# A change to a kernel

A Trainium2 kernel in raw Bass. Each change is traced through the code before it is run; then its result is given, and at the end why.

## The inputs

From the reference program:

~~~python
D_MODEL = 1024
BATCH = 1
SEQ = 256
DEPTH = 1
DEC_BATCH = 8
DEC_SEQ = 8
PAST_LEN = 2048
PAGE_SIZE = 128
SSD_INNER = 2 * D_MODEL
SSD_HEAD_DIM = 64
SSD_HEADS = SSD_INNER // SSD_HEAD_DIM
SSD_STATE = 128
SSD_GROUPS = 4
SSD_HPG = SSD_HEADS // SSD_GROUPS
CONV_K = 4
CONV_DIM = SSD_INNER + 2 * SSD_GROUPS * SSD_STATE
SSD_CHUNK = 128
GLA_HEADS = 4
GLA_KEY_DIM = D_MODEL // 2
GLA_VAL_DIM = D_MODEL
GLA_DK = GLA_KEY_DIM // GLA_HEADS
GLA_DV = GLA_VAL_DIM // GLA_HEADS
GLA_GATE_RANK = 16
GLA_TAU = 16.0
GLA_CHUNK = 64
N_EXPERTS = 16
N_EXPERT_GROUPS = 4
EXPERTS_PER_GROUP = N_EXPERTS // N_EXPERT_GROUPS
TOP_K = 2
EXPERT_FF = D_MODEL // 2
EPS = 1e-6
IN_SIZES = (SSD_INNER, CONV_DIM, SSD_HEADS, GLA_KEY_DIM, GLA_KEY_DIM, GLA_VAL_DIM, GLA_VAL_DIM,
            GLA_GATE_RANK, D_MODEL, D_MODEL)
IN_DIM = sum(IN_SIZES)
IN_OFFSETS = tuple(int(o) for o in np.cumsum(IN_SIZES)[:-1])
kernel_name = "hybrid_ssd_gla_moe_adaln_step"
~~~

The reference program's inputs, by name, type and shape:

~~~text
x_prompt: float32 [1, 256, 1024]
x_sample: float32 [8, 8, 1024]
c_prompt: float32 [1, 1024]
c_sample: float32 [8, 1024]
state_conv: float32 [1, 8, 3, 3072]
state_ssm: float32 [1, 8, 32, 64, 128]
state_gla: float32 [1, 8, 4, 128, 256]
w_ada: float32 [1, 1024, 6144]
b_ada: float32 [1, 6144]
norm1_w: float32 [1, 1024]
w_in: float32 [1, 1024, 10288]
conv_w: float32 [1, 4, 3072]
conv_b: float32 [1, 3072]
dt_bias: float32 [1, 32]
a_log: float32 [1, 32]
d_skip: float32 [1, 32]
ssd_norm_w: float32 [1, 2048]
w_ssd_br: float32 [1, 2048, 1024]
gla_gate_up: float32 [1, 16, 512]
gla_gate_b: float32 [1, 512]
gla_norm_w: float32 [1, 256]
w_gla_br: float32 [1, 1024, 1024]
merge_b: float32 [1, 2048]
w_out: float32 [1, 1024, 1024]
norm2_w: float32 [1, 1024]
w_router: float32 [1024, 16]
router_bias: float32 [16]
w_exp_gate: float32 [1, 16, 1024, 512]
w_exp_up: float32 [1, 16, 1024, 512]
w_exp_down: float32 [1, 16, 512, 1024]
final_norm_w: float32 [1024]
~~~

## The kernel

This version passes the check below. Parts that the changes do not touch are left out, as marked.

~~~python
from contextlib import ExitStack
import numpy as np
import concourse.bass as bass
from concourse import mybir
ALU = mybir.AluOpType
ACT = mybir.ActivationFunctionType
AX = mybir.AxisListType
F32 = mybir.dt.float32
U8 = mybir.dt.uint8
P = 128
D = 1024
KT = D // P
NP_, NS, ST = 256, 8, 8
NSAMP = NS * ST
T = NP_ + NSAMP
NSEQ = 1 + NS
HEADS, HD, NSTATE, GROUPS = 32, 64, 128, 4
PAIRS = HEADS // 2
PPG = PAIRS // GROUPS
GH, GDK, GDV = 4, 128, 256
RANK = 16
CONVK = 4
NX, NBC = 16, 8
# ... lines 24 to 30 stand in the diff
NEG = -3.0e38
LEVELS = [1, 256, 128, 64, 32, 16, 8, 4, 2]
NL = len(LEVELS)
MASKED = LEVELS[2:]
EXTW = CONVK - 1 + NP_ + NS * (CONVK - 1 + ST)
S0 = CONVK - 1 + NP_
SW = CONVK - 1 + ST
V_ADA, V_N1, V_N2, V_FIN, V_CB, V_SSDN, V_MRG = 0, 48, 56, 64, 72, 96, 112
# ... lines 39 to 45 stand in the diff
    def w_in(col, tiles):
        return [("in", col + 256 * i) for i in range(tiles // 2)]
    out = [("ada", c) for c in range(8)]
    out += w_in(W_Q, 4) + w_in(W_K, 4) + w_in(W_V, 8)
    p2 = w_in(W_R, 8) + w_in(W_B, 4) + w_in(W_C, 4) + w_in(W_X, 16)
    for i, c in enumerate(p2):
# ... lines 52 to 65 left out
C_SSD = C_GLA + 4
C_OUT = C_SSD + 8
C_MOE = C_OUT + 4
# ... lines 69 to 74 stand in the diff
    with ctx:
        def sb(name, shape, dt=F32):
            return ctx.enter_context(nc.sbuf_tensor(name, shape, dt))
        def sem(name):
            return ctx.enter_context(nc.semaphore(name))
        ring = sb("ring", [P, R, CH])
        cst = sb("cst", [P, NC])
# ... lines 82 to 84 left out
        hF = sb("hF", [P, KT, T])
        regA = sb("regA", [P, 5632])
# ... lines 87 to 90 left out
        oF = sb("oF", [P, KT, T])
        rF = sb("rF", [P, KT, T])
        bcF = sb("bcF", [P, NBC, T])
        xsF = sb("xsF", [P, NX, T])
# ... lines 95 to 107 left out
        G = sb("G", [P, 9900])
# ... lines 109 to 111 left out
            def take(self, *dims, part=P):
                n = int(np.prod(dims))
                a = self.region[0:part, self.at:self.at + n]
                self.at += n
                assert self.at <= self.width, (self.at, self.width)
                if len(dims) == 2:
                    a = a.rearrange("p (a b) -> p a b", a=dims[0])
                if len(dims) == 3:
                    a = a.rearrange("p (a b c) -> p a b c", a=dims[0], b=dims[1])
                return a
# ... lines 122 to 164 left out
        moe = Carve(G, 9900)
        gbF = moe.take(KT, T)
        rs4 = moe.take(GROUPS, T)
        sgt = moe.take(4, T)
        actF = moe.take(2, 4, T)
        combF = moe.take(T)
        scr = moe.take(3, E)
        bi = moe.take(12, 4)
        pair = moe.take(12, 6)
        gsc = moe.take(3, 4)
        geq = moe.take(3, 4)
        gone = moe.take(3, 4)
        mx = moe.take(3, 1)
        mx2 = moe.take(3, 1)
        mb = moe.take(3, E)
# ... lines 180 to 190 stand in the diff
        def ps(name):
            return ctx.enter_context(nc.psum_tensor(name, [P, 512], F32))
        pj = [ps("pjA"), ps("pjB")]
        b = [ps(f"bank{i}") for i in range(6)]
        ident = cst[:, C_ID:C_ID + P]
        upper = cst[:, C_U:C_U + P]
        after = cst[:, C_R:C_R + P]
        ones = cst[:, C_ONE:C_ONE + P]
        cmask = cst[:, C_CM:C_CM + T]
        dmask = cst[:, C_DM:C_DM + T]
        reset = cst[:, C_RS:C_RS + T]
        upper_s = cst[0:NSAMP, C_US:C_US + NSAMP]
        after_s = cst[0:NSAMP, C_RSS:C_RSS + NSAMP]
# ... lines 204 to 209 stand in the diff
        s_ready = [sem(f"s_ready{i}") for i in range(R)]
        s_ld0 = sem("s_ld0")
        s_ld1 = sem("s_ld1")
# ... lines 213 to 297 left out
        s_rtv = sem("s_rtv")
        s_ctr = sem("s_ctr")
        s_ctc = sem("s_ctc")
        s_cbb = sem("s_cbb")
        s_cbx = sem("s_cbx")
        s_sg = sem("s_sg")
        s_au = sem("s_au")
        s_ac = sem("s_ac")
# ... lines 306 to 312 stand in the diff
            def __init__(self, eng, s, at=0):
                self.eng, self.s, self.n = eng, s, at
            def __call__(self, ins):
                ins.then_inc(self.s, 1)
                self.n += 1
            def wait(self):
                self.eng.wait_ge(self.s, self.n)
# ... lines 320 to 332 left out
        def tile_done(eng, g):
            i, half = tile_chunk(g)
            eng.wait_ge(s_used if half else s_first, i + 1)
        @block.sync
        def _(sp):
            def load(i):
                if i >= R:
                    sp.wait_ge(s_used, i - R + 1)
                sp.dma_start(ring[:, i % R, :], d["w"][i]).then_inc(s_ready[i % R], 16)
            def gla_in(hd):
                if hd:
                    sp.wait_ge(s_o, hd)
                    sp.wait_ge(s_gsa, 8 * hd)
                sp.dma_start(sgi, d["sg"][hd]).then_inc(s_sgi, 16)
            def gla_out(hd, bp):
                sp.wait_ge(s_gsa, 8 * hd + 2 * bp + 2)
                sp.dma_start(d["sg_new"][hd, :, 2 * bp:2 * bp + 2], sgo[:, bp % 2]).then_inc(s_sgo[bp % 2], 16)
# ... lines 350 to 360 left out
            def ssd_out(q):
                sp.wait_ge(s_sa, 2 * q + 2)
                sp.dma_start(d["ss_new"][q], so[:, q % 2]).then_inc(s_sout[q % 2], 16)
                sp.wait_ge(s_pfc, q + 1)
                sp.dma_start(d["ssm_p"][q], fin2[:, q % 2]).then_inc(s_pf_out[q % 2], 16)
# ... lines 366 to 387 left out
            nxt = C_P3 + LEAD
            for q in range(PAIRS):
                while nxt <= C_P3 + 3 * q // 4 + R - 1 and nxt < C_MOE:
                    load(nxt)
                    nxt += 1
                ssd_out(q)
                if q + 2 < PAIRS:
                    ssd_in(q + 2)
            while nxt < C_GLA + 2:
                load(nxt)
# ... lines 398 to 405 stand in the diff
            sp.wait_ge(s_out, 16 * 2)
            sp.wait_ge(s_pst, 16 * GH)
            for i in range(2):
                sp.wait_ge(s_sout[i], 16 * (PAIRS // 2))
                sp.wait_ge(s_pf_out[i], 16 * (PAIRS // 2))
                sp.wait_ge(s_sgo[i], 16 * 8)
        @block.tensor
        def _(pe):
            def chunk(i):
                pe.wait_ge(s_ready[i % R], 16 * (i // R + 1))
                return w8(i)
            def proj(g, rhs=None):
                i, half = tile_chunk(g)
# ... lines 419 to 424 left out
                mm.then_inc(s_used if half else s_first, 1)
            def ada(i, c):
                w = chunk(i)
                for half in range(2):
# ... lines 429 to 432 left out
                    mm.then_inc(s_used if half else s_first, 1)
# ... lines 434 to 551 left out
            def b_turn(t):
                c0, c1, rows = TT[t]
# ... lines 554 to 616 left out
            for q in range(PAIRS):
# ... lines 618 to 643 left out
                x_, xd = xdt[:, q % 2], xdd[:, q % 2]
# ... lines 645 to 693 left out
            def tile(w, half, src, k0, first, last):
# ... lines 695 to 697 left out
                mm.then_inc(s_used if half else s_first, 1)
            pe.wait_ge(s_ev, 80)
            pe.wait_ge(s_onv, 14)
            for c in range(4):
                w = chunk(C_GLA + c)
                for half in range(2):
                    if c:
                        pe.wait_ge(s_mxv, 2 * c + half - 1)
                    tile(w, half, oF, 0, True, True)
            pe.wait_ge(s_ynv, 21)
            for c in range(4):
                for h in range(2):
                    w = chunk(C_SSD + 2 * c + h)
                    for half in range(2):
                        if h == 0:
                            pe.wait_ge(s_mxv, 8 + 2 * (2 * c + half - 2) + 1 if c else 7 + half)
                        tile(w, half, xsF, h * KT, h == 0, h == 1)
            pe.wait_ge(s_mxv, 24)
            for c in range(4):
                w = chunk(C_OUT + c)
                for half in range(2):
                    if c:
                        pe.wait_ge(s_mxv, 24 + 3 * (2 * c + half - 2) + 2)
                    tile(w, half, gbF, 0, True, True)
            norm_sums(2, hF)
            pe.wait_ge(s_h, 2)
            for t, (c0, c1, rows) in enumerate(TT):
                for k in range(KT):
# ... lines 726 to 778 stand in the diff
        def level_of(j):
            hd, lv = divmod(j, NL)
            size = LEVELS[lv]
# ... lines 782 to 785 left out
        def _(act):
            for dst, src in ((cst[:, :], "cst"), (oF[:, :, :], "x"), (scF[:, :, :], "c"), (vec[:, :], "vec"),
                             (lvw[:, :], "lvm")):
                act.dma_start(dst, d[src]).then_inc(s_ld0, 16)
            for dst, src in ((cvs[:, :, :], d["cvs"]), (wdt[:, :, :], d["wdt"]), (wgl[:, :, :], d["wgl"]),
# ... lines 791 to 793 left out
                act.dma_start(dst, src).then_inc(s_ld1, 16)
            act.wait_ge(s_ld0, 16 * 5)
            act.activation(scF[:, :, :], scF[:, :, :], ACT.Silu).then_inc(s_silc, 1)
# ... lines 797 to 803 left out
            act.activation(glr[:, :], b[1][0:RANK, 0:T], ACT.Copy).then_inc(s_glrc, 1)
            def evac(g):
                tile_done(act, g)
                src = pj[g % 2][:, 0:T]
                if g < 4:
                    act.activation(qF[:, g, :], src, ACT.Copy, scale=float(GDK) ** -0.5).then_inc(s_ev, 1)
                elif g < 8:
                    act.activation(kF[:, g - 4, :], src, ACT.Copy).then_inc(s_ev, 1)
# ... lines 812 to 850 left out
            for s in range(N2):
# ... lines 852 to 899 left out
                if 25 <= s < 28:
                    t = s - 25
                    rows = TT[t][2]
# ... lines 903 to 909 left out
            for q in range(PAIRS):
# ... lines 911 to 916 left out
                act.activation(eb, b[1][:, T:512], ACT.Copy).then_inc(s_ebc, 1)
# ... lines 918 to 928 left out
                act.activation(fin2[:, q % 2, :], b[2][:, T:T + P], ACT.Copy).then_inc(s_pfc, 1)
                for t in afterwards:
                    evac(48 + t)
            for g in range(GROUPS):
                act.activation(zF[:, 4 * g:4 * g + 4, :], zF[:, 4 * g:4 * g + 4, :], ACT.Silu).then_inc(s_sil, 1)
# ... lines 934 to 937 left out
            for t in range(8):
                evac(72 + t)
                if t < GROUPS:
                    act.wait_ge(s_ysm, t + 1)
                    act.activation(zF[:, 4 * t:4 * t + 4, :], xsF[:, 4 * t:4 * t + 4, :], ACT.Square).then_inc(s_ysq, 1)
# ... lines 943 to 948 left out
            act.wait_ge(s_rtp, 1)
            act.wait_ge(s_set, 5)
# ... lines 951 to 971 stand in the diff
                for j in (2 * s, 2 * s + 1):
                    if j < NL * GH and j % NL:
# ... lines 974 to 1008 left out
                if s == 22:
                    pool.wait_ge(s_dtv, 4)
                    pool.tensor_tensor(dtm[0:NSAMP], dta[0:NSAMP, 2:3, :].to_broadcast([NSAMP, NS, HEADS]),
                                       seqm.unsqueeze(2).to_broadcast([NSAMP, NS, HEADS]), ALU.mult).then_inc(s_dtm, 1)
            for q in range(PAIRS):
                g = q // PPG
                if q % PPG == 0:
# ... lines 1016 to 1028 left out
                    pool.tensor_tensor(bm[0:NSAMP], bT[0:NSAMP, 2:3, g * P:g * P + P].to_broadcast([NSAMP, NS, P]),
                                       seqm.unsqueeze(2).to_broadcast([NSAMP, NS, P]), ALU.mult).then_inc(s_bm, 1)
                x_ = xdt[:, q % 2]
                o_ = xdd[:, q % 2]
# ... lines 1033 to 1038 left out
                pool.tensor_tensor(byhead(o_[:, 0:2]), byhead(x_[:, 0:2]),
                                   wdec[:, 0:2, hs].unsqueeze(3).to_broadcast([P, 2, 2, HD]), ALU.mult).then_inc(s_xdd, 1)
                pool.tensor_tensor(byhead(o_[:, 2:3]), byhead(x_[:, 0:1]),
                                   wdec[:, 2:3, hs].unsqueeze(3).to_broadcast([P, 1, 2, HD]), ALU.mult).then_inc(s_xdd, 1)
                pool.tensor_tensor(byhead(o_[0:NSAMP, 3:4]), byhead(x_[0:NSAMP, 2:3]),
                                   wdec[0:NSAMP, 3:4, hs].unsqueeze(3).to_broadcast([NSAMP, 1, 2, HD]),
                                   ALU.mult).then_inc(s_xdd, 1)
                pool.wait_ge(s_sin[q % 2], 16 * (q // 2 + 1))
                if q >= 2:
# ... lines 1048 to 1058 stand in the diff
            if g == 0:
                for i in range(2):
                    dve.memset(cbm[64:P, i, NP_:T], 0.0)
            dve.tensor_tensor(o_[:, 0:NP_], b[3][:, 0:NP_], cmask[:, 0:NP_], ALU.mult).then_inc(s_cbc, 1)
            dve.tensor_tensor(o_[0:NSAMP, NP_:T], b[3][0:NSAMP, NP_:T], cmask[0:NSAMP, NP_:T], ALU.mult).then_inc(s_cbc, 1)
            dve.tensor_copy(o_[:, T:T + P], b[3][:, T:T + P]).then_inc(s_cbc, 1)
        @block.vector
        def _(dve):
# ... lines 1067 to 1071 left out
            def norm(n, src, scale_add=None):
                dve.tensor_tensor(hF[:, :, :], src, src, ALU.mult).then_inc(s_nsq, 1)
                dve.wait_ge(s_nss, n)
                dve.tensor_scalar(rst[:, :], b[0][:, 0:T], 1.0 / D, EPS, ALU.mult, ALU.add).then_inc(s_nvar, 1)
                dve.wait_ge(s_nsd, n)
                nv(dve.reciprocal(rst[:, :], rst[:, :]))
                nv.wait()
            def modulate(shift, scale, w):
                nv(dve.scalar_tensor_tensor(modA[:, :, :], mod[:, scale:scale + 8, :], 1.0,
                                            vec[:, w:w + 8].unsqueeze(2).to_broadcast([P, KT, NSEQ]), ALU.add, ALU.mult))
                nv.wait()
# ... lines 1083 to 1087 left out
                nv.wait()
                dve.tensor_tensor(hs, hs, mod[:, shift:shift + 8, 1:].unsqueeze(3).to_broadcast([P, KT, NS, ST]),
                                  ALU.add).then_inc(s_h, 1)
# ... lines 1091 to 1093 left out
            dve.wait_ge(s_used, 8)
# ... lines 1095 to 1125 left out
            def merge(j):
# ... lines 1127 to 1142 left out
                ins = dve.copy_predicated(a[:, 0:NP_], m[:, 0:NP_], bank[:, 0:NP_])
                if size <= ST:
                    ins = dve.copy_predicated(a[0:NSAMP, NP_:T], m[0:NSAMP, NP_:T], bank[0:NSAMP, NP_:T])
# ... lines 1146 to 1157 left out
            def conv(ct):
                c = chan(ct)
                row = ext[:, ct % 2, :]
                dst = bcF[:, ct, :] if ct < 8 else xsF[:, ct - 8, :]
# ... lines 1162 to 1255 left out
            for hd in range(GH):
                for v in range(2):
                    o_ = oF[:, 2 * hd + v, :]
# ... lines 1259 to 1262 left out
            for q in range(PAIRS):
# ... lines 1264 to 1303 left out
                for half in range(2):
                    dve.wait_ge(s_sn, 2 * q + half + 1)
                    bank = b[5] if half == 0 else b[3]
                    o_ = so[:, q % 2, 4 * half:4 * half + 4]
# ... lines 1308 to 1342 left out
            def residual(src, base, t, chain, tmp):
# ... lines 1344 to 1348 left out
                chain.wait()
                chain(dve.tensor_tensor(seqs(x_), seqs(x_), seqs(tmp), ALU.add))
            for t in range(8):
                dve.wait_ge(s_used if t % 2 else s_first, C_OUT + t // 2 + 1)
                residual(pj[t % 2], 16, t, mv, rs4[:, t % 2, :])
            mv.wait()
# ... lines 1355 to 1358 left out
            rt = Chain(dve, s_rtv)
            def step(ins):
                rt(ins)
                rt.wait()
# ... lines 1363 to 1368 left out
            def flat(a):
                return a.rearrange("p a b -> p (a b)")
            bie = flat(bi).rearrange("p (a b) -> p a b", a=3)
            dve.wait_ge(s_rta, 2)
            st.wait()
# ... lines 1374 to 1377 left out
            step(dve.tensor_reduce(flat(gsc).unsqueeze(2), pair, AX.X, ALU.max))
            first_largest(gone, gsc, EG, prio4, geq)
            mb4 = flat(mb).rearrange("p (a b) -> p a b", a=12)
            step(dve.tensor_tensor(mb4, bi, flat(gone).unsqueeze(2).to_broadcast([P, 12, EPG]), ALU.mult))
            step(dve.tensor_scalar(gone, gone, 1.0, -NEG, ALU.subtract, ALU.mult))
            step(dve.tensor_tensor(mb4, mb4, flat(gone).unsqueeze(2).to_broadcast([P, 12, EPG]), ALU.add))
# ... lines 1384 to 1415 stand in the diff
            norm(3, x2)
            for t in range(8):
                dve.scalar_tensor_tensor(hF[:, t, :], x2[:, t, :], vec[:, V_FIN + t:V_FIN + t + 1], rst[:, :],
                                         ALU.mult, ALU.mult).then_inc(s_f, 1)
def constants():
    c = np.zeros((P, NC), np.float32)
# ... lines 1422 to 1433 left out
    r = np.ones(T, np.float32)
# ... lines 1435 to 1437 left out
    c[:NSAMP, C_US:C_US + NSAMP] = us
    c[:NSAMP, C_RSS:C_RSS + NSAMP] = same & (s[:, None] > s[None, :])
# ... lines 1440 to 1445 stand in the diff
        m[:, n, 0:P] = m[:, n, P:2 * P] = blk
        if size <= ST:
            m[:NSAMP, n, NP_:T] = blk[:NSAMP, :NSAMP]
    return c, m.reshape(P, -1).view(np.int32)
def kernel(**inputs):
# ... lines 1451 to 1481 left out
    ds = np.repeat(a["d_skip"][0].reshape(PAIRS, 2), HD, axis=1)
# ... lines 1483 to 1486 left out
    cst, lvm = constants()
# ... lines 1488 to 1498 left out
    outs = {
        "y": (P, KT, T), "conv_new": (P, NCONV, NSEQ * 3), "ssm_p": (PAIRS, NSTATE, P), "gla_p": (GH, GDK, GDV),
        "ss_new": (PAIRS, NSTATE, NS, P), "sg_new": (GH, GDK, NS, GDV),
    }
    nc = _bacc.Bacc("TRN2", target_bir_lowering=False, num_devices=1)
    arrays = {f"in_{k}": np.ascontiguousarray(v) for k, v in arrays.items()}
# ... lines 1505 to 1510 stand in the diff
    y = o["y"].transpose(2, 1, 0).reshape(T, D)
    cv = o["conv_new"].transpose(2, 1, 0).reshape(NSEQ, 3, NCONV * P)
    sp = o["ssm_p"].transpose(0, 2, 1).reshape(1, 1, HEADS, HD, NSTATE)
    ss = o["ss_new"].transpose(2, 0, 3, 1).reshape(1, NS, HEADS, HD, NSTATE)
    sg = o["sg_new"].transpose(2, 0, 1, 3)[None]
    outs_ = (y[None, :NP_], y[NP_:].reshape(NS, ST, D), cv[None, :1], sp, o["gla_p"][None, None], cv[None, 1:], ss, sg)
    return tuple(np.ascontiguousarray(v) for v in outs_)
~~~

## The check

Each version is built for the chip and then run in the instruction-level simulator with its race detector on. The run must end, and the outputs must be finite and agree with the reference within bounds. A version can fail by a data race, a semaphore race, a deadlock, NaN or inf, wrong values, a read of memory that it has not written, or a refusal by the build. The simulator fills memory that was never written with NaN and refuses most reads of bytes that still belong to an earlier tile. The race detector takes semaphore waits and drains, with what follows from them, as order. Queue order serves between TensorE's matmuls and transposes, except in the row-tile case below; on another engine it does not order a compute instruction's write after an earlier compute instruction's read, whatever the distance. It also counts as data races, when nothing orders them, two engines on one PSUM bank and 32-partition quadrant, reads included; two matmuls from different row tiles of one tiling mode into one bank and quadrant; and two Pool instructions in which different Q7 cores both read or both write the same 16 partitions, the cores being counted from each operand's start partition. A wait on an engine's compute instruction covers its earlier compute instructions. Most reads of SBUF or PSUM bytes last written under another tensor's name are refused, padding included.

## Change 1, to the kernel above

~~~diff
--- before.py
+++ after.py
@@ -24,7 +24,10 @@
 NCONV = NX + NBC
 E, EG, EPG, FF = 16, 4, 4, 512
 EPS = 1e-6
-ROUTER_STEPS = 29
+ROUTER_OS = 25
+TOP = 2
+CAP = 64
+XROWS = TOP * T
 TAU = 16.0
 R = 6
 CH = 2048
@@ -39,7 +42,8 @@
 V_CW, V_GB, V_GN, V_DS = 128, 224, 228, 230
 NV = V_DS + PAIRS
 C_ID, C_U, C_R, C_ONE, C_CM, C_DM, C_RS, C_US, C_RSS, C_SEQ, C_PR = 0, 128, 256, 384, 512, 832, 1152, 1472, 1536, 1600, 1608
-NC = C_PR + 16 + 4
+C_YR = C_PR + 16 + 4
+NC = C_YR + 16
 W_Z, W_X, W_B, W_C, W_DT, W_Q, W_K, W_V, W_R, W_GLR, W_GA, W_GB = (
     0, 2048, 4096, 4608, 5120, 5152, 5664, 6176, 7200, 8224, 8240, 9264)
 def weight_order():
@@ -69,6 +73,9 @@
 N_CHUNK = len(ORDER)
 F_SLOT = [5, 9, 14, 18]
 N2 = 32
+DISPATCH_META = 5
+DISPATCH_STEPS = 13
+assert N_CHUNK - C_MOE == 6 * E and R == 6 and XROWS % P == 0
 LEAD = R - 2
 def build(nc, d):
     ctx = ExitStack()
@@ -180,11 +187,30 @@
         eq = moe.take(3, E)
         o1 = moe.take(3, E)
         o2 = moe.take(3, E)
-        comb = moe.take(3, E)
+        os_ = moe.take(3, E)
+        pos = moe.take(3, 3 * E)
+        comb = pos[:, 2]
+        picks = moe.take(3, 3 * E)
+        sel = moe.take(TOP, 9)
+        cnt = moe.take(E)
+        cin = moe.take(E)
+        mf = moe.take(E + 1)
+        meta = sb("meta", [P, E + 1], mybir.dt.int32)
+        idx = sb("idx", [P, TOP, 6], mybir.dt.uint32)
         wr = sb("wr", [P, KT, E])
         rb = sb("rb", [P, E])
         combB = xsF
         yacc = rF
+        hT = regA[:, 2560:5632].rearrange("p (a c) -> p a c", a=3)
+        xsf = xsF[:, :, :].rearrange("p k t -> p (k t)")
+        xe = xsf[:, 0:2048].rearrange("p (b c) -> p b c", b=2)
+        yE = xsf[:, 2048:4096].rearrange("p (b c) -> p b c", b=2)
+        y2 = xsf[:, 0:3072].rearrange("p (a c) -> p a c", a=3)
+        off = oF[:, :, :].rearrange("p k t -> p (k t)")
+        heF = off[:, 0:2 * KT * CAP].rearrange("p (b k c) -> p b k c", b=2, k=KT)
+        bcf = bcF[:, :, :].rearrange("p k t -> p (k t)")
+        sgE = bcf[:, 0:8 * CAP].rearrange("p (b c) -> p b c", b=2)
+        actE = bcf[:, 8 * CAP:16 * CAP].rearrange("p (b c) -> p b c", b=2)
         x2 = zF[:, 0:KT, :]
         osq = regA[:, 0:KT * T].rearrange("p (k t) -> p k t", t=T)
         rsg = gF
@@ -204,6 +230,7 @@
         seqm = cst[0:NSAMP, C_SEQ:C_SEQ + NS]
         prio16 = cst[:, C_PR:C_PR + 16]
         prio4 = cst[:, C_PR + 16:C_PR + 20]
+        yrow = cst[:, C_YR:C_YR + E]
         TT = [(0, P, P), (P, 2 * P, P), (NP_, T, NSAMP)]
         s_first = sem("s_first")
         s_used = sem("s_used")
@@ -306,7 +333,40 @@
         s_dn = sem("s_dn")
         s_ya = sem("s_ya")
         s_f = sem("s_f")
+        s_ht = sem("s_ht")
+        s_htc = sem("s_htc")
+        s_rank = sem("s_rank")
+        s_dsp = sem("s_dsp")
+        s_pad = sem("s_pad")
+        s_xd = sem("s_xd")
+        s_xe = [sem("s_xe0"), sem("s_xe1")]
+        s_xt2 = sem("s_xt2")
+        s_hea = sem("s_hea")
+        s_hev = sem("s_hev")
+        s_esg = sem("s_esg")
+        s_eac = sem("s_eac")
+        s_eya = sem("s_eya")
+        s_eyv = sem("s_eyv")
+        s_yd = [sem("s_yd0"), sem("s_yd1")]
+        s_y12 = [sem("s_y12a"), sem("s_y12b"), sem("s_y12c")]
+        s_cmb = sem("s_cmb")
+        s_yt = sem("s_yt")
+        s_ytc = sem("s_ytc")
         block = ctx.enter_context(nc.Block())
+        last_peel = E // 2 - 1
+        def few(eng):
+            eng.wait_ge(s_dsp, DISPATCH_META)
+            return eng.value_load(meta[0:1, E:E + 1], min_val=0, max_val=T) <= CAP
+        def expert_pairs(eng, body):
+            body(0, True, False)
+            with eng.Fori(1, last_peel) as i:
+                body(i, False, False)
+            body(last_peel, False, True)
+        def expert_slot(j):
+            return (C_MOE + j) % R
+        def expert_chunk(eng, e, j):
+            eng.wait_ge(s_ready[expert_slot(j)], 16 * e + 16 * ((C_MOE + j) // R + 1))
+            return ring[:, expert_slot(j), :]
         def w8(i):
             return ring[:, i % R, :].rearrange("p (k c) -> p k c", k=8)
         class Chain:
@@ -398,8 +458,37 @@
                 nxt += 1
             sp.wait_ge(s_yss, GROUPS)
             sp.dma_start(x2, d["x"]).then_inc(s_x, 16)
-            for i in range(nxt, N_CHUNK):
+            for i in range(nxt, C_MOE + R):
                 load(i)
+            def next_expert(e, j):
+                sp.wait_ge(s_used, 6 * e + (C_MOE + j + 1))
+                sp.dma_start(ring[:, expert_slot(j), :], d["w"][6 * e + (C_MOE + R + j)]).then_inc(
+                    s_ready[expert_slot(j)], 16)
+            def tokens_in(e, v):
+                at = sp.value_load(meta[0:1, bass.ds(e, 1)], min_val=0, max_val=XROWS)
+                sp.dma_start(xe[0:CAP, v], d["xd"][bass.ds(at, CAP), :]).then_inc(s_xe[v], 16)
+            sp.wait_ge(s_pad, 16)
+            sp.wait_ge(s_xd, 16 * 6)
+            with sp.If(few(sp)):
+                for v in range(2):
+                    tokens_in(v, v)
+                def two(i, first, last):
+                    for v in range(2):
+                        e = 2 * i + v
+                        if not last:
+                            sp.wait_ge(s_xt2, e + 1)
+                            tokens_in(e + 2, v)
+                        if not (last and v):
+                            for j in range(6):
+                                next_expert(e, j)
+                        sp.wait_ge(s_eya, e + 1)
+                        sp.wait_ge(s_eyv, e + 1)
+                        sp.dma_start(d["yd"][e], yE[0:CAP, v]).then_inc(s_yd[v], 16)
+                expert_pairs(sp, two)
+            with sp.Else():
+                with sp.Fori(0, E - 1) as e:
+                    for j in range(6):
+                        next_expert(e, j)
             sp.dma_start(d["conv_new"], ncv[:, :, :]).then_inc(s_out, 16)
             sp.wait_ge(s_f, KT)
             sp.dma_start(d["y"], hF[:, :, :]).then_inc(s_out, 16)
@@ -726,53 +815,115 @@
                     mm = pe.matmul(b[1][0:rows, t * E:(t + 1) * E], hF[:, k, c0:c1], wr[:, k, :],
                                    start=(k == 0), stop=(k == KT - 1))
             mm.then_inc(s_rtp, 1)
-            pe.wait_ge(s_rtv, ROUTER_STEPS)
             for t, (c0, c1, rows) in enumerate(TT):
-                mm = pe.transpose(b[2][0:E, c0:c1], comb[0:rows, t, :], ident[0:rows, 0:rows])
-            mm.then_inc(s_ctr, 1)
-            pe.wait_ge(s_ctc, 1)
-            for e in range(E):
-                if e >= 2:
-                    pe.wait_ge(s_cbx, e - 1)
-                pe.matmul(b[4 + e % 2][:, 0:T], ident[0:E, e:e + 1].to_broadcast([E, P]), combF[0:E, :],
-                          start=True, stop=True).then_inc(s_cbb, 1)
-            for e in range(E):
-                i0 = C_MOE + 6 * e
-                for part, (base, done) in enumerate(((0, lambda n: (s_sg, n)), (2, lambda n: (s_au, n)))):
-                    for f in range(4):
-                        n = 4 * e + f
-                        i = i0 + 2 * part + f // 2
-                        w = chunk(i) if f % 2 == 0 else w8(i)
+                for half in range(2):
+                    n = 2 * t + half
+                    if n >= 4:
+                        pe.wait_ge(s_htc, n - 3)
+                    for k in range(4):
+                        mm = pe.transpose(b[2 + n % 4][0:rows, k * P:k * P + P], hF[:, 4 * half + k, c0:c1], ident)
+                    mm.then_inc(s_ht, 1)
+            pe.wait_ge(s_rtv, ROUTER_OS)
+            for t, rows in enumerate((P, P, NSAMP)):
+                for u in range(t):
+                    pe.matmul(b[1][:, 64 + t * E:64 + t * E + E], ones, os_[:, u, :], start=(u == 0), stop=False)
+                pe.matmul(b[1][:, 64 + t * E:64 + t * E + E], upper[0:rows, :], os_[0:rows, t, :],
+                          start=(t == 0), stop=True)
+            for u, rows in enumerate((P, P, NSAMP)):
+                mm = pe.matmul(b[1][:, 64 + 3 * E:64 + 4 * E], ones[0:rows, :], os_[0:rows, u, :],
+                               start=(u == 0), stop=(u == 2))
+            mm.then_inc(s_rank, 1)
+            def turn_tokens(i, v):
+                pe.wait_ge(s_xe[v], 16 * i + 16)
+                for k in range(KT):
+                    mm = pe.transpose(b[k // 4][:, (k % 4) * CAP:(k % 4 + 1) * CAP], xe[0:CAP, v, k * P:k * P + P],
+                                      ident[0:CAP, 0:CAP])
+                mm.then_inc(s_xt2, 1)
+            with pe.If(few(pe)):
+                pe.wait_ge(s_htc, 6)
+                turn_tokens(0, 0)
+                def two(i, first, last):
+                    for v in range(2):
+                        e = 2 * i + v
+                        pe.wait_ge(s_hea, e + 1)
+                        pe.wait_ge(s_hev, e + 1)
+                        for part, used in ((0, s_esg), (1, s_eac)):
+                            if not first:
+                                pe.wait_ge(used, e - 1)
+                            for f in range(4):
+                                if f % 2 == 0:
+                                    w = expert_chunk(pe, e, 2 * part + f // 2).rearrange("p (k c) -> p k c", k=8)
+                                for k in range(KT):
+                                    mm = pe.matmul(b[2 + 2 * part + v][:, f * CAP:(f + 1) * CAP],
+                                                   w[:, k, (f % 2) * P:(f % 2) * P + P], heF[:, v, k, :],
+                                                   start=(k == 0), stop=(k == KT - 1))
+                                if f % 2:
+                                    mm.then_inc(s_used, 1)
+                        if not (last and v):
+                            turn_tokens(i + v, 1 - v)
+                        pe.wait_ge(s_eac, e + 1)
+                        for c in range(2):
+                            w = expert_chunk(pe, e, 4 + c).rearrange("p (k c) -> p k c", k=4)
+                            if not (first and v == 0):
+                                pe.wait_ge(s_eyv if c else s_eya, e)
+                            for k in range(4):
+                                mm = pe.matmul(pj[c][0:CAP, :], actE[:, v, k * CAP:(k + 1) * CAP], w[:, k, :],
+                                               start=(k == 0), stop=(k == 3))
+                            mm.then_inc(s_used, 1)
+                expert_pairs(pe, two)
+                for t, (c0, c1, rows) in enumerate(TT):
+                    pe.wait_ge(s_cmb, 2 * t + 2)
+                    for half in range(2):
+                        n = 2 * t + half
                         if n >= 2:
-                            pe.wait_ge(*done(n - 1))
-                        for k in range(KT):
-                            mm = pe.matmul(b[base + n % 2][:, 0:T], w[:, k, (f % 2) * P:(f % 2) * P + P], hF[:, k, :],
-                                           start=(k == 0), stop=(k == KT - 1))
-                        mm.then_inc(s_used if f % 2 else s_first, 1)
-                for c in range(2):
-                    i = i0 + 4 + c
-                    pe.wait_ge(s_ready[i % R], 16 * (i // R + 1))
-                    wd = ring[:, i % R, :].rearrange("p (k c) -> p k c", k=4)
-                    for t in range(4):
-                        n = 8 * e + 4 * c + t
-                        if n >= 2:
-                            pe.wait_ge(s_ya, n - 1)
+                            pe.wait_ge(s_ytc, n - 1)
                         for k in range(4):
-                            if n == 8 * e:
-                                pe.wait_ge(s_ac, 4 * e + k + 1)
-                            mm = pe.matmul(pj[n % 2][:, 0:T], wd[:, k, t * P:t * P + P], actF[:, e % 2, k, :],
-                                           start=(k == 0), stop=(k == 3))
-                        mm.then_inc(s_first if t == 0 else s_used if t == 3 else s_dn, 1)
+                            at = (4 * half + k) * P
+                            mm = pe.transpose(b[n % 2][:, k * P:k * P + rows], hT[0:rows, t, at:at + P],
+                                              ident[0:rows, 0:rows])
+                        mm.then_inc(s_yt, 1)
+            with pe.Else():
+                pe.wait_ge(s_htc, 6)
+                for t, (c0, c1, rows) in enumerate(TT):
+                    mm = pe.transpose(b[2][0:E, c0:c1], comb[0:rows, t * E:(t + 1) * E], ident[0:rows, 0:rows])
+                mm.then_inc(s_ctr, 1)
+                pe.wait_ge(s_ctc, 1)
+                for e in range(E):
+                    if e >= 2:
+                        pe.wait_ge(s_cbx, e - 1)
+                    pe.matmul(b[4 + e % 2][:, 0:T], ident[0:E, e:e + 1].to_broadcast([E, P]), combF[0:E, :],
+                              start=True, stop=True).then_inc(s_cbb, 1)
+                def two(i, first, last):
+                    for v in range(2):
+                        e = 2 * i + v
+                        for part, used in ((0, s_sg), (1, s_au)):
+                            for f in range(4):
+                                if f % 2 == 0:
+                                    w = expert_chunk(pe, e, 2 * part + f // 2).rearrange("p (k c) -> p k c", k=8)
+                                if not (first and v == 0 and f < 2):
+                                    pe.wait_ge(used, 4 * e + f - 1)
+                                for k in range(KT):
+                                    mm = pe.matmul(b[2 * part + f % 2][:, 0:T], w[:, k, (f % 2) * P:(f % 2) * P + P],
+                                                   hF[:, k, :], start=(k == 0), stop=(k == KT - 1))
+                                mm.then_inc(s_used if f % 2 else s_first, 1)
+                        for c in range(2):
+                            w = expert_chunk(pe, e, 4 + c).rearrange("p (k c) -> p k c", k=4)
+                            for t in range(4):
+                                if not (first and v == 0 and c == 0 and t < 2):
+                                    pe.wait_ge(s_ya, 8 * e + (4 * c + t - 1))
+                                for k in range(4):
+                                    if c == 0 and t == 0:
+                                        pe.wait_ge(s_ac, 4 * e + (k + 1))
+                                    mm = pe.matmul(pj[t % 2][:, 0:T], w[:, k, t * P:t * P + P], actF[:, v, k, :],
+                                                   start=(k == 0), stop=(k == 3))
+                                mm.then_inc(s_dn, 1) if t < 3 else mm.then_inc(s_used, 1)
+                expert_pairs(pe, two)
             norm_sums(3, hF)
-        def down_done(eng, n):
-            e, t = divmod(n, 8)
-            i = C_MOE + 6 * e + 4 + t // 4
-            if t % 4 == 0:
-                eng.wait_ge(s_first, i + 1)
-            elif t % 4 == 3:
-                eng.wait_ge(s_used, i + 1)
+        def down_done(eng, e, c, t):
+            if t < 3:
+                eng.wait_ge(s_dn, 6 * e + (3 * c + t + 1))
             else:
-                eng.wait_ge(s_dn, 4 * e + 2 * (t // 4) + t % 4)
+                eng.wait_ge(s_used, 6 * e + (C_MOE + 5 + c))
         def halves(a, n, size):
             v = a[:, 0:n].rearrange("p (b s) -> p b s", s=size)
             return v[:, :, 0:size // 2], v[:, :, size // 2:size], v
@@ -951,21 +1102,62 @@
             act.activation(scr[:, 0:2, :], b[1][:, 0:2 * E].rearrange("p (a b) -> p a b", a=2),
                            ACT.Sigmoid).then_inc(s_rta, 1)
             act.activation(scr[0:NSAMP, 2, :], b[1][0:NSAMP, 2 * E:3 * E], ACT.Sigmoid).then_inc(s_rta, 1)
-            act.wait_ge(s_ctr, 1)
-            act.activation(combF[0:E, :], b[2][0:E, 0:T], ACT.Copy).then_inc(s_ctc, 1)
-            for e in range(E):
-                act.wait_ge(s_cbb, e + 1)
-                act.activation(combB[:, e, :], b[4 + e % 2][:, 0:T], ACT.Copy).then_inc(s_cbx, 1)
-            for n in range(4 * E):
-                e, f = divmod(n, 4)
-                i = C_MOE + 6 * e + f // 2
-                act.wait_ge(s_used if f % 2 else s_first, i + 1)
-                if n >= 4:
-                    act.wait_ge(s_au, n - 3)
-                act.activation(sgt[:, n % 4, :], b[n % 2][:, 0:T], ACT.Silu).then_inc(s_sg, 1)
+            for n in range(6):
+                t, half = divmod(n, 2)
+                rows = TT[t][2]
+                act.wait_ge(s_ht, n + 1)
+                act.activation(hT[0:rows, t, half * 512:half * 512 + 512], b[2 + n % 4][0:rows, :],
+                               ACT.Copy).then_inc(s_htc, 1)
+            with act.If(few(act)):
+                def first_half(e, v):
+                    act.wait_ge(s_xt2, e + 1)
+                    act.activation(heF[:, v, 0:4, :], b[0][:, 0:4 * CAP].rearrange("p (k c) -> p k c", k=4),
+                                   ACT.Copy).then_inc(s_hea, 1)
+                first_half(0, 0)
+                def two(i, first, last):
+                    for v in range(2):
+                        e = 2 * i + v
+                        act.wait_ge(s_used, 6 * e + (C_MOE + 2))
+                        if not first:
+                            act.wait_ge(s_eac, e - 1)
+                        act.activation(sgE[:, v, :], b[2 + v][:, 0:4 * CAP], ACT.Silu).then_inc(s_esg, 1)
+                        if not (last and v):
+                            first_half(e + 1, 1 - v)
+                        act.wait_ge(s_used, 6 * e + (C_MOE + 5))
+                        if not first:
+                            act.wait_ge(s_yd[v], 16 * i)
+                        act.activation(yE[0:CAP, v, 0:512], pj[0][0:CAP, :], ACT.Copy).then_inc(s_eya, 1)
+                expert_pairs(act, two)
+                for n in range(6):
+                    t, half = divmod(n, 2)
+                    c0, c1, rows = TT[t]
+                    act.wait_ge(s_yt, n + 1)
+                    act.activation(yacc[:, 4 * half:4 * half + 4, c0:c1],
+                                   b[n % 2][:, :].rearrange("p (k c) -> p k c", k=4)[:, :, 0:rows],
+                                   ACT.Copy).then_inc(s_ytc, 1)
+            with act.Else():
+                act.wait_ge(s_ctr, 1)
+                act.activation(combF[0:E, :], b[2][0:E, 0:T], ACT.Copy).then_inc(s_ctc, 1)
+                for e in range(E):
+                    act.wait_ge(s_cbb, e + 1)
+                    act.activation(combB[:, e, :], b[4 + e % 2][:, 0:T], ACT.Copy).then_inc(s_cbx, 1)
+                def two(i, first, last):
+                    for v in range(2):
+                        e = 2 * i + v
+                        for f in range(4):
+                            if f % 2:
+                                act.wait_ge(s_used, 6 * e + (C_MOE + f // 2 + 1))
+                            else:
+                                act.wait_ge(s_first, 4 * e + (C_MOE + f // 2 + 1))
+                            if not (first and v == 0):
+                                act.wait_ge(s_au, 4 * e + (f - 3))
+                            act.activation(sgt[:, f, :], b[f % 2][:, 0:T], ACT.Silu).then_inc(s_sg, 1)
+                expert_pairs(act, two)
             root(3)
         @block.gpsimd
         def _(pool):
+            pool.dma_start(d["xd"][XROWS:XROWS + CAP, :], d["w"][0][0:CAP // 2].rearrange("p (a c) -> (p a) c", a=2)
+                           ).then_inc(s_pad, 16)
             pool.wait_ge(s_ld1, 16 * 8)
             pool.wait_ge(s_ld0, 16 * 5)
             for s in range(N2 + 1):
@@ -1048,11 +1240,33 @@
                     pool.wait_ge(s_sout[q % 2], 16 * (q // 2))
                 pool.tensor_tensor(byhead(so[:, q % 2]), byhead(sn[:, q % 2]),
                                    EB[:, :, hs].unsqueeze(3).to_broadcast([P, NS, 2, HD]), ALU.mult).then_inc(s_sm, 1)
-            pool.wait_ge(s_cbx, E)
-            for n in range(4 * E):
-                e, f = divmod(n, 4)
-                pool.wait_ge(s_au, n + 1)
-                pool.tensor_tensor(actF[:, e % 2, f, :], actF[:, e % 2, f, :], combB[:, e, :], ALU.mult).then_inc(s_ac, 1)
+            pool.wait_ge(s_dsp, DISPATCH_STEPS)
+            pool.wait_ge(s_htc, 6)
+            for t, (c0, c1, rows) in enumerate(TT):
+                for j in range(TOP):
+                    pool.indirect_dma_start(out=d["xd"][:, :],
+                                            out_offset=bass.IndirectOffsetOnAxis(ap=idx[0:rows, j, t:t + 1], axis=0),
+                                            in_=hT[0:rows, t, :], in_offset=None).then_inc(s_xd, 16)
+            with pool.If(few(pool)):
+                for v in range(2):
+                    pool.wait_ge(s_yd[v], 16 * (E // 2))
+                pool.wait_ge(s_xd, 16 * 6)
+                for t, (c0, c1, rows) in enumerate(TT):
+                    for j, dst in enumerate((hT, y2)):
+                        pool.indirect_dma_start(out=dst[0:rows, t, :], out_offset=None,
+                                                in_=d["yd"].rearrange("e r c -> (e r) c"),
+                                                in_offset=bass.IndirectOffsetOnAxis(ap=idx[0:rows, j, 3 + t:4 + t], axis=0)
+                                                ).then_inc(s_y12[t], 16)
+            with pool.Else():
+                pool.wait_ge(s_cbx, E)
+                def two(i, first, last):
+                    for v in range(2):
+                        e = 2 * i + v
+                        for f in range(4):
+                            pool.wait_ge(s_au, 4 * e + (f + 1))
+                            pool.tensor_tensor(actF[:, v, f, :], actF[:, v, f, :], combB[:, bass.ds(e, 1), :].rearrange("p a t -> p (a t)"),
+                                               ALU.mult).then_inc(s_ac, 1)
+                expert_pairs(pool, two)
         def masked_cb(dve, g):
             dve.wait_ge(s_cb, g + 1)
             o_ = cbm[:, g % 2, :]
@@ -1384,32 +1598,85 @@
             first_largest(o1, mb, E, prio16, eq)
             step(dve.scalar_tensor_tensor(mb, o1, NEG, mb, ALU.mult, ALU.add))
             first_largest(o2, mb, E, prio16, eq)
-            step(dve.tensor_tensor(o1, o1, o2, ALU.add))
-            step(dve.tensor_tensor(o1, o1, scr, ALU.mult))
-            step(dve.tensor_reduce(mx, o1, AX.X, ALU.add))
+            step(dve.tensor_tensor(os_, o1, o2, ALU.add))
+            assert rt.n == ROUTER_OS, rt.n
+            step(dve.tensor_tensor(mb, os_, scr, ALU.mult))
+            step(dve.tensor_reduce(mx, mb, AX.X, ALU.add))
             step(dve.reciprocal(mx, mx))
-            rt(dve.tensor_tensor(comb, o1, mx.to_broadcast([P, 3, E]), ALU.mult))
-            assert rt.n == ROUTER_STEPS, rt.n
-            for e in range(E):
-                for f in range(4):
-                    n = 4 * e + f
-                    i = C_MOE + 6 * e + 2 + f // 2
-                    if e >= 2:
-                        dve.wait_ge(s_used, C_MOE + 6 * (e - 1))
-                    dve.wait_ge(s_sg, n + 1)
-                    dve.wait_ge(s_used if f % 2 else s_first, i + 1)
-                    dve.tensor_tensor(actF[:, e % 2, f, :], sgt[:, n % 4, :], b[2 + n % 2][:, 0:T],
-                                      ALU.mult).then_inc(s_au, 1)
-                for t in range(8):
-                    n = 8 * e + t
-                    down_done(dve, n)
-                    if e == 0:
-                        dve.tensor_copy(yacc[:, t, :], pj[n % 2][:, 0:T]).then_inc(s_ya, 1)
-                    else:
-                        if t == 0:
-                            dve.wait_ge(s_ya, n)
-                        dve.tensor_tensor(yacc[:, t, :], yacc[:, t, :], pj[n % 2][:, 0:T], ALU.add).then_inc(s_ya, 1)
-            dve.wait_ge(s_ya, 8 * E)
+            step(dve.tensor_tensor(comb.rearrange("p (a b) -> p a b", a=3), mb, mx.to_broadcast([P, 3, E]), ALU.mult))
+            ds_ = Chain(dve, s_dsp)
+            def dstep(ins):
+                ds_(ins)
+                ds_.wait()
+            dve.wait_ge(s_rank, 1)
+            ranks = b[1][:, 64:64 + 3 * E].rearrange("p (a b) -> p a b", a=3)
+            dstep(dve.tensor_copy(cnt, b[1][:, 64 + 3 * E:64 + 4 * E]))
+            dstep(dve.tensor_tensor_scan(cin, ones[:, 0:E], cnt, 0.0, ALU.mult, ALU.add))
+            dstep(dve.tensor_tensor(mf[:, 0:E], cin, cnt, ALU.subtract))
+            dstep(dve.tensor_reduce(mf[:, E:E + 1], cnt, AX.X, ALU.max))
+            dstep(dve.tensor_copy(meta[:, :], mf))
+            assert ds_.n == DISPATCH_META, ds_.n
+            for n, first_row in ((0, mf[:, 0:E]), (1, yrow)):
+                dstep(dve.tensor_tensor(pos[:, n].rearrange("p (a b) -> p a b", a=3), ranks,
+                                        first_row.unsqueeze(1).to_broadcast([P, 3, E]), ALU.add))
+            for j, o_ in enumerate((o1, o2)):
+                dstep(dve.tensor_tensor(picks, pos, flat(o_).unsqueeze(1).to_broadcast([P, 3, 3 * E]), ALU.mult))
+                dstep(dve.tensor_reduce(sel[:, j, :].unsqueeze(2),
+                                        picks.rearrange("p a (b c) -> p (a b) c", b=3), AX.X, ALU.add))
+            dstep(dve.tensor_scalar(sel[:, :, 0:6], sel[:, :, 0:6], -1.0, None, ALU.add))
+            dstep(dve.tensor_copy(idx[:, :, :], sel[:, :, 0:6]))
+            assert ds_.n == DISPATCH_STEPS, ds_.n
+            with dve.If(few(dve)):
+                def second_half(e, v):
+                    dve.wait_ge(s_xt2, e + 1)
+                    dve.tensor_copy(heF[:, v, 4:8, :], b[1][:, 0:4 * CAP].rearrange("p (k c) -> p k c", k=4)
+                                    ).then_inc(s_hev, 1)
+                second_half(0, 0)
+                def two(i, first, last):
+                    for v in range(2):
+                        e = 2 * i + v
+                        dve.wait_ge(s_used, 6 * e + (C_MOE + 4))
+                        dve.wait_ge(s_esg, e + 1)
+                        dve.tensor_tensor(actE[:, v, :], sgE[:, v, :], b[4 + v][:, 0:4 * CAP], ALU.mult).then_inc(s_eac, 1)
+                        if not (last and v):
+                            second_half(e + 1, 1 - v)
+                        dve.wait_ge(s_used, 6 * e + (C_MOE + 6))
+                        if not first:
+                            dve.wait_ge(s_yd[v], 16 * i)
+                        dve.tensor_copy(yE[0:CAP, v, 512:1024], pj[1][0:CAP, :]).then_inc(s_eyv, 1)
+                expert_pairs(dve, two)
+                for t, (c0, c1, rows) in enumerate(TT):
+                    dve.wait_ge(s_y12[t], 32)
+                    dve.tensor_scalar(hT[0:rows, t, :], hT[0:rows, t, :], sel[0:rows, 0, 6 + t:7 + t], None,
+                                      ALU.mult).then_inc(s_cmb, 1)
+                    dve.wait_ge(s_cmb, 2 * t + 1)
+                    dve.scalar_tensor_tensor(hT[0:rows, t, :], y2[0:rows, t, :], sel[0:rows, 1, 6 + t:7 + t],
+                                             hT[0:rows, t, :], ALU.mult, ALU.add).then_inc(s_cmb, 1)
+                dve.wait_ge(s_ytc, 6)
+            with dve.Else():
+                def two(i, first, last):
+                    for v in range(2):
+                        e = 2 * i + v
+                        for f in range(4):
+                            if not first:
+                                dve.wait_ge(s_used, 6 * e + (C_MOE - 6))
+                            dve.wait_ge(s_sg, 4 * e + (f + 1))
+                            if f % 2:
+                                dve.wait_ge(s_used, 6 * e + (C_MOE + 3 + f // 2))
+                            else:
+                                dve.wait_ge(s_first, 4 * e + (C_MOE + 3 + f // 2))
+                            dve.tensor_tensor(actF[:, v, f, :], sgt[:, f, :], b[2 + f % 2][:, 0:T],
+                                              ALU.mult).then_inc(s_au, 1)
+                        for t in range(8):
+                            down_done(dve, e, t // 4, t % 4)
+                            if first and v == 0:
+                                dve.tensor_copy(yacc[:, t, :], pj[t % 2][:, 0:T]).then_inc(s_ya, 1)
+                            else:
+                                if t == 0:
+                                    dve.wait_ge(s_ya, 8 * e)
+                                dve.tensor_tensor(yacc[:, t, :], yacc[:, t, :], pj[t % 2][:, 0:T], ALU.add).then_inc(s_ya, 1)
+                expert_pairs(dve, two)
+                dve.wait_ge(s_ya, 8 * E)
             for t in range(8):
                 residual(yacc[:, t, :], 40, t, mv, rs4[:, t % 2, :])
             mv.wait()
@@ -1440,6 +1707,7 @@
     c[:NSAMP, C_SEQ:C_SEQ + NS] = (s[:, None] // ST) == np.arange(NS)[None, :]
     c[:, C_PR:C_PR + 16] = 16 - np.arange(16)
     c[:, C_PR + 16:C_PR + 20] = 4 - np.arange(4)
+    c[:, C_YR:C_YR + E] = CAP * np.arange(E)
     m = np.zeros((P, len(MASKED), T), np.uint8)
     for n, size in enumerate(MASKED):
         blk = (i[:, None] // size == i[None, :] // size) & (i[:, None] % size < size // 2) & (i[None, :] % size >= size // 2)
@@ -1505,6 +1773,8 @@
     d = {k[3:]: nc.dram_tensor(k, v.shape, mybir.dt.from_np(v.dtype), kind="ExternalInput").ap() for k, v in arrays.items()}
     for k, shape in outs.items():
         d[k] = nc.dram_tensor(f"out_{k}", shape, F32, kind="ExternalOutput").ap()
+    d["xd"] = nc.dram_tensor("xd", (XROWS + CAP, D), F32, kind="Internal").ap()
+    d["yd"] = nc.dram_tensor("yd", (E, CAP, D), F32, kind="Internal").ap()
     build(nc, d)
     r = _run(nc, [arrays], core_ids=[0]).results[0]
     o = {k: np.asarray(r[f"out_{k}"]) for k in outs}
~~~

### Trace

1. Hunks in order.
 - Constants: `ROUTER_OS = 25`, `TOP`, `CAP = 64`, `XROWS = 640`, `C_YR`, `DISPATCH_META = 5`, `DISPATCH_STEPS = 13`.
 - Buffers: new carves of `G`; tensors `meta` and `idx`; views `hT` (regA), `xe`/`yE`/`y2` (xsF), `heF` (oF), `sgE`/`actE` (bcF).
 - New semaphores; helpers `few`, `expert_pairs`, `expert_chunk`.
 - Sync: a branch with token loads, `yd` stores and ring reloads.
 - Tensor: hF transposes into banks 2 to 5, rank sums in `b[1]`, two expert loops.
 - Act, pool, vector: matching halves. Pool scatters to `xd` and gathers from `yd`.
 - `C_YR` constants; DRAM tensors `xd` and `yd`.

2. Does `assert rt.n == ROUTER_OS` hold? The old total was 29, with five steps from the `o1`+`o2` sum onward. That leaves 24 before it, and `os_` is step 25. The dispatch chain is copy, scan, subtract, max, `meta` copy = 5, then 2 + 4 + 1 + 1 = 13. Both assertions hold.

3. Does the carve fit 9900 words? `gbF` to `combF` take 2560+1280+1280+2560+320 = 8000. The small tiles add about 805, giving about 8805. It fits. `hT` is 3072 words, 2560:5632, exactly the end of regA. `xe`/`yE` reach word 4096 of 5120, and `y2` ends at 3072.

4. Are ranks and indices right? For t=1, `ones` times tile 0 plus `upper` times tile 1 gives an inclusive count, if `upper` is the usual triangle (its fill is left out). Adding the exclusive start `mf` and then -1.0 gives a unique row in 0..639. `picks` regroups to [P,9,16], so `sel` holds xd rows at 0:3, yd rows at 3:6 and weights at 6:9. `idx` takes 0:6, and the gathers use `3 + t`. These agree. The rank groups run one after another, so a `start` clears only bits already finished with, as the Trainium skill's PSUM page puts it.

5. Is memory written before it is read? `tokens_in` reads 64 rows from at most row 640, so up to row 703. The six scatters cover 0..639, and the pool's weight rows cover 640..703. The sync engine waits for `s_pad` 16 and `s_xd` 96 first. Every `yd[e]` gets 64 full rows. Tile 2 rows from 64 up are computed but never used as indices, because of `idx[0:rows, ...]`.

6. Few branch, first trip (e=0). PE waits `s_xe[0]` 16, turns the tokens into `b[0]`, `b[1]`, and waits `s_hea`, `s_hev` 1. Gates go to `b[2]`, ups to `b[4]`. `turn_tokens(0, 1)` waits `s_xe[1]` 16. The down products go to `pj[0]`, `pj[1]`. Does turning expert 1 overwrite `b[0]` before it is read? Those two waits at the top of e=0 already cover act and vector.

7. Middle trip (i=3, v=1, e=7). `turn_tokens(4, 0)` waits `s_xe[0]` 80, the fifth load of slot 0, expert 8. The gate bank `b[3]` waits `s_esg` 6, expert 5's read. `sgE[1]` waits `s_eac` 6, and `yE[1]` waits `s_yd[1]` 48, which is experts 1, 3, 5. The chunk wait is 16·7 plus the base. All match. On the last trip (e=15) there is no turn and no reload.

8. Could sync starve PE? At e it loads tokens e+2 before the weight reloads, and PE's turn of e+1 uses a load issued one trip earlier. `next_expert(e, 4)` needs the down product of e, which needs only chunks already resident. There is no cycle.

9. Does `y2` overwrite live data? It covers `xe` and part of `yE`. Pool waits both `s_yd` at 128, and the last store follows expert 15's down product, so all earlier PE reads are done. `hT` is overwritten after `s_xd` 96. The combine waits 32 on `s_y12[t]`, then `s_cmb`. PE waits `2 * t + 2`, and vector ends on `s_ytc` 6. Ordered.

10. Else branch counts: `s_first` rises 4 per expert and act waits `4e + C_MOE + f//2 + 1`. `s_dn` rises 6, waited at `6e + 3c + t + 1`. `actF` reuse waits `6e + C_MOE - 6`, expert e-2 complete. These agree.

11. Is `b[1]` free when the Else branch gates start? Vector reads `ranks` from `b[1]` in dispatch steps 6 and 7, but `few(pe)` waits only `s_dsp` 5. In Else, PE then waits `s_htc` 6, `s_ctc` and `s_cbx`, all from act, which itself waits only for 5. Gate f=1 of expert 0 writes `b[2 * part + f % 2]`, that is `b[1]`, with its wait skipped by `first and v == 0 and f < 2`. Nothing orders that write after steps 6 and 7. This is a bank race, but only when Else is taken.

12. Does the few branch share it? There `b[1]` is first written by `turn_tokens(0, 0)` after `s_xe`. That load follows `s_xd` 96, and the scatters follow `s_dsp` 13. Closed there.

13. Which branch runs? The 640 picks over 16 experts average 40, and Else needs some expert above 64. The router values are not printed. `CAP = 64` leaves room above the mean, but shared conditioning could skew the routing.

14. Remaining doubts. The six scatters and the pad write name `xd` without waits between them, though their rows are disjoint. The Trainium skill asks for unique indices within one DMA, and they are. Whether regA's tail was still being read by an output DMA lies in left-out lines.

15. Weighing: the one concrete fault is the unordered `b[1]` write in Else, a data race that depends on the inputs. On the few path the riskiest new access is the reuse of `b[0]`/`b[1]` by `turn_tokens`, closed by `pe.wait_ge(s_hea, e + 1)` and `pe.wait_ge(s_hev, e + 1)`. With mean load 40 against a cap of 64, the few path is the likelier one. The forecast is a pass, with a data race as the main alternative.

Verdict before the run: it passes the check (chance of passing: 62 in 100).

### Result

The version failed with a data race.

~~~text
PsumBankConflict: PSUM bank conflict (core 0): PE WRITE(bank1) and the earlier DVE READ(bank1) both use PSUM bank 3, partitions 0-31, and nothing orders them: the earlier instruction is DVE instruction #731 and engine PE is only synchronized with DVE instructions through #729.
Prior Instruction I-8099 : DVE TensorTensor wait:S[s_dsp]>=6 out=[dt.float32@G_set+8498:[[9900, 128], [1, 48]]] in=[dt.float32@bank1_set+64:[[512, 128], [1, 48]], dt.float32@cst_set+1628:[[1644, 128], [0, 3], [1, 16]]] op=AluOpType.add  update:S[s_dsp]++1
Current Instruction I-4317 :  PE Matmult out=[dt.float32@bank1_set:[[512, 128], [1, 320]]] in=[dt.float32@hF_set:[[2560, 128], [1, 320]], dt.float32@ring_set+4224:[[12288, 128], [1, 128]]] start_tensor_calc=True stop_tensor_calc=False tile_size=(128, 128) tile_position=(0, 0) 
~~~

## Trying a fix

Step 11 found this fault. DVE #731, waiting `s_dsp` 6, is dispatch step 7 reading `ranks` from `bank1`. The PE matmul with `ring_set+4224`, 128 words into a slot, is expert 0's gate f=1. PE is synchronized only through #729; it needs `s_dsp` 7.

~~~diff
--- before.py
+++ after.py
@@ -884,4 +884,5 @@
                         mm.then_inc(s_yt, 1)
             with pe.Else():
+                pe.wait_ge(s_dsp, DISPATCH_META + 2)
                 pe.wait_ge(s_htc, 6)
                 for t, (c0, c1, rows) in enumerate(TT):
~~~

Steps 6 and 7 are the last readers of `ranks`, so a wait for 7 orders both before every bank write in Else. Neither step needs anything from that branch, and the chain raises `s_dsp` one at a time, so no deadlock or semaphore race follows. The few path already waits through the scatters. The other Else counts agree when recounted; the remaining risk is a later fault in Else, such as the dynamic `combB` read, that this race hid. Chance of passing: 82 in 100.

The patched version passed the check.

The run confirms that the wait removes the race and that the check passes with it; the patched version was not run on a chip. The patch cures the fault. It gives up only the overlap of PE's first work in the Else branch, from the `comb` transposes on, with dispatch steps 6 and 7, since the wait stands before that work rather than before the first write of `b[1]`, where it would also serve.

## Why change 1 failed

The check's rule decides: two engines on one PSUM bank and quadrant need an order, reads included. Before change 1, `s_rtv` 29 stood before the gates and vector read no ranks.

The PSUM page of the Trainium skill calls such an overlap a hardware error with wrong data, and the bytes overlap here. Spoiled ranks would reach `idx` and the scatters. On a chip. PE first waits for 15 act copies (one through `s_ctc`, 14 through `s_cbx`), so an actual overlap is unlikely; not run.

The trace in hindsight. Step 11 found the pair exactly, and step 12 rightly clears the few branch for `b[1]`. Step 15 lost the forecast: its "With mean load 40 against a cap of 64" lets a mean stand for the largest of 16 counts. The branch tests the maximum, `dve.tensor_reduce(mf[:, E:E + 1], cnt, AX.X, ALU.max)`. Printed code also shows correlated routing: `first_largest(gone, gsc, EG, prio4, geq)` narrows a token to one group of four experts, so both picks fall there, and the 256 prompt tokens are one sequence under one modulation.

The router values are not printed, so the branch could not be settled before the run. But a proven race in a branch that the inputs may select, against no bound that excludes it, should have outweighed an average. The reported matmul stands in Else, so the failing run did take that branch.

Step 13 gave the same average but rightly left the branch open; step 15 turned it into a forecast by ranking the pass first. The recounted sums hold: small tiles 805, dispatch 13, `s_first` 4 per expert. The patched version keeps the cap and all loops of the change and differs by its one wait.

To carry over. When a value loaded at run time opens a branch after a partial semaphore count, check in both branches which PSUM accesses above that count, reads included, remain unordered with another engine's accesses to the same bank and quadrant. Do not dismiss a branch by an average when its test takes a maximum.
